# Index top-k selection: new split of the six blocks between the ScalarE sign counts and the VectorE comparison counts, with resized and retyped scratch outputs

A Trainium2 kernel in raw Bass, reviewed for correctness before it was run.

## The reference

~~~python
import jax, jax.numpy as jnp
from jax import lax
import numpy as np
D_MODEL = 1024
BATCH = 1
SEQ = 1024
DEPTH = 2
CHUNK = 64
Q_BLOCK = 128
HEAD_DIM = 64
ROT_DIM = HEAD_DIM // 4
ROPE_THETA = 500000.0
EPS = 1e-6
N_FOX_HEADS = 8
N_DSA_HEADS = 8
N_IDX_HEADS = 8
IDX_DIM = 64
TOPK_MAX = 256
FOX_W = N_FOX_HEADS * HEAD_DIM
DSA_W = N_DSA_HEADS * HEAD_DIM
EVEN_SIZES = (FOX_W, FOX_W, FOX_W, N_FOX_HEADS,
              DSA_W, HEAD_DIM, HEAD_DIM,
              N_IDX_HEADS * IDX_DIM, IDX_DIM, N_IDX_HEADS)
EVEN_IN = FOX_W * 3 + N_FOX_HEADS + DSA_W + 2 * HEAD_DIM + N_IDX_HEADS * IDX_DIM + IDX_DIM + N_IDX_HEADS
EVEN_MIX = FOX_W + DSA_W
N_SWA_HEADS = 16
N_SWA_KV = 2
WINDOW = 128
WINDOW_CHUNKS = WINDOW // CHUNK
ODD_SIZES = (N_SWA_HEADS * HEAD_DIM, N_SWA_KV * HEAD_DIM, N_SWA_KV * HEAD_DIM)
ODD_IN = N_SWA_HEADS * HEAD_DIM + 2 * N_SWA_KV * HEAD_DIM
ODD_MIX = N_SWA_HEADS * HEAD_DIM
D_FF = 2816
CONV_W = 3
N_EVEN = (DEPTH + 1) // 2
N_ODD = DEPTH // 2
kernel_name = 'hybrid_fox_dsa_swa_convffn'
F32 = jnp.float32
def rmsnorm(x, g):
    xf = x.astype(F32)
    y = xf * lax.rsqrt(jnp.mean(xf * xf, axis=-1, keepdims=True) + EPS)
    return (y * g.astype(F32)).astype(x.dtype)
def rope_tables(positions):
    inv_freq = ROPE_THETA ** (-jnp.arange(0, ROT_DIM, 2, dtype=F32) / ROT_DIM)
    ang = positions.astype(F32)[..., None] * inv_freq
    return jnp.cos(ang)[:, :, None, :], jnp.sin(ang)[:, :, None, :]
def partial_rope(x, cos, sin):
    half = ROT_DIM // 2
    xf = x.astype(F32)
    x1, x2, rest = xf[..., :half], xf[..., half:ROT_DIM], xf[..., ROT_DIM:]
    out = jnp.concatenate([x1 * cos - x2 * sin, x2 * cos + x1 * sin, rest], axis=-1)
    return out.astype(x.dtype)
def split_cols(t, sizes):
    return jnp.split(t, [int(o) for o in np.cumsum(sizes)[:-1]], axis=-1)
def forgetting_attention(q, k, v, log_f):
    B, S, H, D = q.shape
    nb = S // Q_BLOCK
    cum = jnp.cumsum(log_f.astype(F32), axis=1).transpose(0, 2, 1)
    kpos = jnp.arange(S)
    scale = D ** -0.5
    def block(i):
        start = i * Q_BLOCK
        qb = lax.dynamic_slice_in_dim(q, start, Q_BLOCK, axis=1)
        cq = lax.dynamic_slice_in_dim(cum, start, Q_BLOCK, axis=2)
        qpos = start + jnp.arange(Q_BLOCK)
        s = jnp.einsum('bqhd,bkhd->bhqk', qb, k, preferred_element_type=F32) * scale
        s = s + (cq[..., :, None] - cum[..., None, :])
        s = jnp.where(kpos[None, :] <= qpos[:, None], s, -jnp.inf)
        p = jax.nn.softmax(s, axis=-1)
        return jnp.einsum('bhqk,bkhd->bqhd', p.astype(v.dtype), v)
    out = lax.map(block, jnp.arange(nb))
    return out.transpose(1, 0, 2, 3, 4).reshape(B, S, H * D)
def dsa_attention(q, k, v, qi, ki, wi, topk):
    B, S, H, D = q.shape
    nb = S // Q_BLOCK
    kchunk = jnp.arange(S) // CHUNK
    scale = D ** -0.5
    gather = jax.vmap(lambda t, idx: t[idx])
    def block(i):
        start = i * Q_BLOCK
        qchunk = (start + jnp.arange(Q_BLOCK)) // CHUNK
        admissible = kchunk[None, :] <= qchunk[:, None]
        qb = lax.dynamic_slice_in_dim(q, start, Q_BLOCK, axis=1)
        qib = lax.dynamic_slice_in_dim(qi, start, Q_BLOCK, axis=1)
        wib = lax.dynamic_slice_in_dim(wi, start, Q_BLOCK, axis=1)
        dots = jnp.einsum('bqhd,bkd->bqhk', qib, ki, preferred_element_type=F32)
        iscore = jnp.einsum('bqhk,bqh->bqk', jax.nn.relu(dots), wib.astype(F32))
        iscore = jnp.where(admissible[None], iscore, -jnp.inf)
        _, sel = lax.top_k(iscore, topk)
        valid = (sel // CHUNK) <= qchunk[None, :, None]
        k_sel = gather(k, sel)
        v_sel = gather(v, sel)
        s = jnp.einsum('bqhd,bqkd->bhqk', qb, k_sel, preferred_element_type=F32) * scale
        s = jnp.where(valid[:, None], s, -jnp.inf)
        p = jax.nn.softmax(s, axis=-1)
        return jnp.einsum('bhqk,bqkd->bqhd', p.astype(v.dtype), v_sel)
    out = lax.map(block, jnp.arange(nb))
    return out.transpose(1, 0, 2, 3, 4).reshape(B, S, H * D)
def swa_sink_attention(q, k, v, sinks):
    B, S, Hq, D = q.shape
    Hkv = k.shape[2]
    G = Hq // Hkv
    nc = S // CHUNK
    pad = WINDOW_CHUNKS - 1
    qc = q.reshape(B, nc, CHUNK, Hkv, G, D)
    kpad = jnp.pad(k.reshape(B, nc, CHUNK, Hkv, D), ((0, 0), (pad, 0), (0, 0), (0, 0), (0, 0)))
    vpad = jnp.pad(v.reshape(B, nc, CHUNK, Hkv, D), ((0, 0), (pad, 0), (0, 0), (0, 0), (0, 0)))
    kb = jnp.concatenate([kpad[:, j:j + nc] for j in range(WINDOW_CHUNKS)], axis=2)
    vb = jnp.concatenate([vpad[:, j:j + nc] for j in range(WINDOW_CHUNKS)], axis=2)
    key_chunk = jnp.arange(nc)[:, None] - pad + jnp.arange(WINDOW_CHUNKS * CHUNK)[None, :] // CHUNK
    valid = key_chunk >= 0
    s = jnp.einsum('bcqhgd,bckhd->bchgqk', qc, kb, preferred_element_type=F32) * (D ** -0.5)
    s = jnp.where(valid[None, :, None, None, None, :], s, -jnp.inf)
    sink = sinks.astype(F32).reshape(1, 1, Hkv, G, 1, 1)
    m = jnp.maximum(jnp.max(s, axis=-1, keepdims=True), sink)
    e = jnp.exp(s - m)
    p = e / (jnp.sum(e, axis=-1, keepdims=True) + jnp.exp(sink - m))
    out = jnp.einsum('bchgqk,bckhd->bcqhgd', p.astype(v.dtype), vb)
    return out.reshape(B, S, Hq * D)
def even_mixer(h, w_in, b_forget, w_out, cos, sin, topk):
    B, S, _ = h.shape
    fq, fk, fv, flog, dq, dk, dv, iq, ik, iw = split_cols(h @ w_in, EVEN_SIZES)
    log_f = jax.nn.log_sigmoid((flog + b_forget).astype(F32))
    fox = forgetting_attention(fq.reshape(B, S, N_FOX_HEADS, HEAD_DIM),
                               fk.reshape(B, S, N_FOX_HEADS, HEAD_DIM),
                               fv.reshape(B, S, N_FOX_HEADS, HEAD_DIM), log_f)
    dq = partial_rope(dq.reshape(B, S, N_DSA_HEADS, HEAD_DIM), cos, sin)
    dk = partial_rope(dk[:, :, None, :], cos, sin)[:, :, 0]
    iq = partial_rope(iq.reshape(B, S, N_IDX_HEADS, IDX_DIM), cos, sin)
    ik = partial_rope(ik[:, :, None, :], cos, sin)[:, :, 0]
    iw = iw * (N_IDX_HEADS ** -0.5)
    dsa = dsa_attention(dq, dk, dv, iq, ik, iw, topk)
    return jnp.concatenate([fox, dsa], axis=-1) @ w_out
def odd_mixer(h, w_qkv, sinks, w_out, cos, sin):
    B, S, _ = h.shape
    q, k, v = split_cols(h @ w_qkv, ODD_SIZES)
    q = partial_rope(q.reshape(B, S, N_SWA_HEADS, HEAD_DIM), cos, sin)
    k = partial_rope(k.reshape(B, S, N_SWA_KV, HEAD_DIM), cos, sin)
    v = v.reshape(B, S, N_SWA_KV, HEAD_DIM)
    return swa_sink_attention(q, k, v, sinks) @ w_out
def conv_ffn(h, w_in, conv_w, conv_b, w_out):
    u = h @ w_in
    C = u.shape[-1]
    u = lax.conv_general_dilated(u, conv_w[:, None, :], window_strides=(1,),
                                 padding=[(CONV_W - 1, 0)],
                                 dimension_numbers=('NWC', 'WIO', 'NWC'),
                                 feature_group_count=C) + conv_b
    gate, val = jnp.split(u, 2, axis=-1)
    return (jax.nn.gelu(gate, approximate=True) * val) @ w_out
def setup_inputs(seed: int = 0) -> dict:
    key = jax.random.key(seed)
    ks = jax.random.split(key, 16)
    n = jax.random.normal
    x = n(ks[0], (BATCH, SEQ, D_MODEL), F32)
    positions = (jax.random.randint(ks[1], (BATCH, 1), 0, 4096)
                 + jnp.arange(SEQ)[None, :]).astype(jnp.int32)
    norm_gains = 1.0 + 0.05 * n(ks[2], (DEPTH, 4, D_MODEL), F32)
    even_w_in = n(ks[3], (N_EVEN, D_MODEL, EVEN_IN), F32) * D_MODEL ** -0.5
    even_b_forget = 3.0 + 0.5 * n(ks[4], (N_EVEN, N_FOX_HEADS), F32)
    even_w_out = n(ks[5], (N_EVEN, EVEN_MIX, D_MODEL), F32) * EVEN_MIX ** -0.5
    odd_w_qkv = n(ks[6], (N_ODD, D_MODEL, ODD_IN), F32) * D_MODEL ** -0.5
    odd_sinks = 0.5 * n(ks[7], (N_ODD, N_SWA_HEADS), F32)
    odd_w_out = n(ks[8], (N_ODD, ODD_MIX, D_MODEL), F32) * ODD_MIX ** -0.5
    ffn_w_in = n(ks[9], (DEPTH, D_MODEL, 2 * D_FF), F32) * D_MODEL ** -0.5
    ffn_conv_w = n(ks[10], (DEPTH, CONV_W, 2 * D_FF), F32) * CONV_W ** -0.5
    ffn_conv_b = 0.01 * n(ks[11], (DEPTH, 2 * D_FF), F32)
    ffn_w_out = n(ks[12], (DEPTH, D_FF, D_MODEL), F32) * D_FF ** -0.5
    return {'x': x, 'positions': positions, 'norm_gains': norm_gains,
            'even_w_in': even_w_in, 'even_b_forget': even_b_forget, 'even_w_out': even_w_out,
            'odd_w_qkv': odd_w_qkv, 'odd_sinks': odd_sinks, 'odd_w_out': odd_w_out,
            'ffn_w_in': ffn_w_in, 'ffn_conv_w': ffn_conv_w, 'ffn_conv_b': ffn_conv_b,
            'ffn_w_out': ffn_w_out}
def reference(x, positions, norm_gains, even_w_in, even_b_forget, even_w_out,
              odd_w_qkv, odd_sinks, odd_w_out, ffn_w_in, ffn_conv_w, ffn_conv_b, ffn_w_out):
    S = x.shape[1]
    topk = min(TOPK_MAX, S // 4)
    cos, sin = rope_tables(positions)
    for layer in range(DEPTH):
        g = norm_gains[layer]
        h = rmsnorm(x, g[0])
        if layer % 2 == 0:
            j = layer // 2
            mix = even_mixer(h, even_w_in[j], even_b_forget[j], even_w_out[j], cos, sin, topk)
        else:
            j = layer // 2
            mix = odd_mixer(h, odd_w_qkv[j], odd_sinks[j], odd_w_out[j], cos, sin)
        x = x + rmsnorm(mix, g[1])
        h = rmsnorm(x, g[2])
        x = x + rmsnorm(conv_ffn(h, ffn_w_in[layer], ffn_conv_w[layer], ffn_conv_b[layer],
                                 ffn_w_out[layer]), g[3])
    return x
_drawn_inputs = setup_inputs
def setup_inputs(seed=0):
    import zlib
    import numpy as np
    out = dict(_drawn_inputs(seed))
    spreads = {}
    factors = {'odd_sinks': 8.0, 'ffn_conv_b': 4.343}
    for name, (base, spread) in spreads.items():
        noise = np.random.default_rng([zlib.crc32(name.encode()), seed]).standard_normal(out[name].shape)
        drawn = base * np.exp(spread * noise) if base else spread * noise
        out[name] = __import__('jax').numpy.asarray(drawn.astype(out[name].dtype))
    for name, factor in factors.items():
        out[name] = (out[name] * factor).astype(out[name].dtype)
    return out
~~~

## The kernel before

This version passed the check below.

Parts that the change does not touch are left out, as marked.

~~~python
from contextlib import ExitStack
import numpy as np
import concourse.bass as bass
from concourse import mybir
F32 = mybir.dt.float32
F32R = mybir.dt.float32r
BF16 = mybir.dt.bfloat16
I32 = mybir.dt.int32
U32 = mybir.dt.uint32
ALU = mybir.AluOpType
ACT = mybir.ActivationFunctionType
AX = mybir.AxisListType
P = 128
T = 1024
D = 1024
KT = D // P
TB = T // P
HALF = 512
HD = 64
CHUNK = 64
ROT = HD // 4
ROPE_THETA = 500000.0
EPS = 1e-6
TOPK = 256
NH = 8
DFF = 2816
FT = DFF // P
NGROUP = FT // 2
BIG = 1e30
VW = HD + 1
C_FQ, C_FV, C_FLOG, C_DQ, C_DK, C_DV, C_IQ, C_IK, C_IW = 0, 1024, 1536, 1544, 2056, 2120, 2184, 2696, 2760
C_OQ, C_OK, C_OV = 0, 1024, 1152
K_ID, K_ROT, K_TRI, K_SWA, K_DSA1, K_CHUNK = 0, 128, 256, 384, 640, 768
K_FREQ, K_EPS, K_ONE, K_NROW, K_BIT, K_END = 896, 897, 898, 899, 908, 940
# ... lines 35 to 56 left out
WIDTH = [(b + 1) * P for b in range(TB)]
PACK = [sum(WIDTH[2:b]) for b in range(TB)]
packed = lambda b: slice(PACK[b], PACK[b] + WIDTH[b])
class Stage:
    used = []
# ... lines 62 to 67 left out
    def sb(self, name, shape, dt=F32, side="left"):
        return self.ctx.enter_context(self.nc.sbuf_tensor(f"{self.name}_{name}", shape, dt, side=side))
    def ps(self, name, shape):
        return self.ctx.enter_context(self.nc.psum_tensor(f"{self.name}_{name}", shape, F32))
    def sem(self, name):
        Stage.used.append(self.nc.alloc_semaphore(f"{self.name}_{name}"))
# ... lines 74 to 104 left out
LAST_STEPS = in_order(
# ... lines 106 to 111 left out
class FrontWeights:
    N_KEY, N_MISC, N_IQ, N_FQK, N_DQ, N_FV = 0, 1, 2, 6, 14, 18
    N_ALL = N_FV + 4
    FV_AT = (2, 3, 0, 1)
    EARLY = 2
    def __init__(self, st, w):
        self.raw = [st.sb(f"raw{s}", [P, KT, P], side="right") for s in range(2)]
        self.w_hi, self.w_lo = st.sb("w_hi", [P, 4, KT, P], F32R, side="right"), st.sb("w_lo", [P, 4, KT, P], F32R, side="right")
        self.prod = [st.ps(f"prod{s}", [P, T]) for s in range(2)]
        self.w_in = [st.sem(f"w_in{s}") for s in range(2)]
# ... lines 122 to 152 left out
def setup_stage(nc, g, x, positions, norm_gains, conv_w, conv_b, b_forget, consts, gain, act, fw):
    with Stage(nc, "setup") as st:
        xin = st.sb("xin", [P, TB, D])
        h = st.sb("h", [P, 2, D])
        junk = st.sb("junk", [P, D], BF16)
        grow = st.sb("grow", [P, D])
        rows = st.sb("rows", [88, 4, P])
# ... lines 160 to 172 left out
        with nc.Block() as block:
# ... lines 174 to 203 left out
            def _(sc):
# ... lines 205 to 208 left out
                def root(b):
                    sc.wait_ge(x_in[b], 16)
                    if b:
                        sc.wait_ge(sq_done, b)
                    sc.activation(junk[:], xin[:, b, :], ACT.Square, accum_out=ss[:, b:b + 1]).then_inc(sq_done, 1)
                    sc.wait_ge(sq_done, b + 1)
                    sc.activation(std[:, b:b + 1], ss[:, b:b + 1], ACT.Sqrt, bias=g.const[:, K_EPS:K_EPS + 1],
# ... lines 216 to 315 left out
def even_front_stage(nc, g, fw, act, fqk, dq, fv, kk, dv, iw, isc, packs, select, rounds):
    N_KEY, N_MISC, N_IQ, N_FQK, N_DQ, N_FV = fw.N_KEY, fw.N_MISC, fw.N_IQ, fw.N_FQK, fw.N_DQ, fw.N_FV
    ROPED = [N_KEY] + [N_IQ + i for i in range(4)] + [N_DQ + i for i in range(4)]
    BLOCKS = range(2, TB)
    NB = len(BLOCKS)
    steps = [(h, b) for h in range(NH) for b in BLOCKS]
    PER = 2 * NB
    FIRST_DOTS = 4
# ... lines 324 to 326 left out
    RELS = len(rel)
# ... lines 328 to 340 left out
    with Stage(nc, "front") as st:
# ... lines 342 to 350 left out
        H = [slice(h * HALF, (h + 1) * HALF) for h in range(2)]
# ... lines 352 to 368 left out
        with nc.Block() as block:
# ... lines 370 to 378 left out
            def _(sc):
# ... lines 380 to 400 left out
                def relu(n):
                    b = steps[n][1]
                    sc.wait_ge(dots_done, n + 1)
                    if n >= RELS:
                        sc.wait_ge(summed, n - RELS + 1)
                    sc.activation(rel[n % RELS][:, 0:WIDTH[b]], bank("dots", n)[:, 0:WIDTH[b]], ACT.Relu).then_inc(rel_done, 1)
                hi(2)
                hi(3)
# ... lines 409 to 459 left out
            def _(pe):
# ... lines 461 to 472 left out
                def dots(n):
# ... lines 474 to 476 left out
                    wait_bank(pe, "dots", n)
                    for c in range(0, WIDTH[b], HALF):
                        e = min(WIDTH[b], c + HALF)
                        mm = packed_scores(pe, bank("dots", n)[:, c:e], qp[h % 4][:, b * P:(b + 1) * P], k_hi[:, c:e], k_lo[:, c:e])
                    mm.then_inc(dots_done, 1)
# ... lines 482 to 527 left out
            def _(dve):
# ... lines 529 to 562 left out
                def forget_cumulation():
                    n = [0]
                    def link(ins):
                        n[0] += 1
                        ins.then_inc(forget_step, 1)
                        dve.wait_ge(forget_step, n[0])
                    z, a, ones = misc[0:NH, :], forget, isc[0:NH, 0:T]
                    link(dve.memset(ones, 1.0))
                    link(dve.tensor_scalar(z, z, g.bf[:, 0:1], None, ALU.add))
# ... lines 572 to 578 left out
                def add_score(n):
                    h, b = steps[n]
                    o, s, weight = isc[:, packed(b)], rel[n % RELS][:, 0:WIDTH[b]], iw[:, b, h:h + 1]
                    dve.wait_ge(rel_done, n + 1)
                    if h == 0:
# ... lines 584 to 616 left out
FIRST_ROPED = 13
SIGNS_BY_TILE = (0, 2, 4, 6, 8, 10, 12, 14, 16, 18, 20)
EARLY_ROUNDS = 29
KB = 1024
class OddFront:
    N_KEY, N_V, N_Q, N_ALL = 0, 1, 2, 10
    ROPED = [0] + [2 + i for i in range(8)]
    COLUMN = [C_OK, C_OV] + [C_OQ + P * i for i in range(8)]
    PAIRS, ROWS = 4, 8
    NG = 4 * TB
    LAST_SLOT = 4 * TB + 4
    EARLY = 2
    def __init__(self, nc, g, st, base, act, new_act, w, sinks, early, w_mix, mix_rows, x_src, x_mid, gains, ps, stats, x_in, x_out, gain_in,
# ... lines 630 to 635 left out
        self.mixed, self.summed, self.h_ready = mixed, summed, h_ready
        def at(nm, shape, dt, offset):
            return nc.alloc_sbuf_tensor_at(f"odd_{nm}", shape, dt, offset=offset)
        K = base
        self.mhi = [at(f"mhi{k}", [P, D], F32R, K + 4 * KB * k) for k in range(KT)]
        self.mraw = [at(f"mraw{k}", [P, D], F32, K + 32 * KB + 4 * KB * k) for k in range(KT)]
        self.mlo = [at(f"mlo{k}", [P, D], F32R, K + 32 * KB + 4 * KB * k) for k in range(KT)]
        W = K + 64 * KB
# ... lines 644 to 653 left out
        self.h = at("h", [P, D], F32, W + 20 * KB)
        self.junk = at("junk", [P, D], BF16, W + 24 * KB)
        k_at = K + 90 * KB + 512
        self.k_hi = [at(f"k_hi{i}", [P, T], F32R, k_at + 4 * KB * i) for i in range(2)]
# ... lines 658 to 755 left out
    def scalar(self, sc, split_w):
        N_KEY, N_V, N_Q, N_ALL, NG = self.N_KEY, self.N_V, self.N_Q, self.N_ALL, self.NG
# ... lines 758 to 820 left out
        def first(b):
            sc.wait_ge(self.y_taken, b + 1)
            if b:
                sc.wait_ge(self.sq2, b)
            sc.activation(self.junk[:], self.t[:], ACT.Square, accum_out=self.ss[0][:, b:b + 1]).then_inc(self.sq1, 1)
        def second(b):
            sc.wait_ge(self.summed, b + 1)
            sc.dma_start(self.x_mid.rearrange("(b p) d -> b p d", p=P)[b], self.x[:]).then_inc(self.x_out[b % 2], 16)
            sc.wait_ge(self.sq1, b + 1)
            sc.activation(self.junk[:], self.x[:], ACT.Square, accum_out=self.ss[1][:, b:b + 1]).then_inc(self.sq2, 1)
        hi(2)
        take(N_KEY)
# ... lines 833 to 891 left out
    def tensor(self, pe):
        N_KEY, N_V, N_Q, N_ALL, NG = self.N_KEY, self.N_V, self.N_Q, self.N_ALL, self.NG
        act, ident = self.act, self.g.const[:, K_ID:K_ID + P]
        H = [slice(h * HALF, (h + 1) * HALF) for h in range(2)]
# ... lines 896 to 981 left out
                              [self.mlo[k][:, h] for h in H], k == 0, k == KT - 1)
            mm.then_inc(self.y_done, 1)
        for n in range(N_ALL):
            project(n)
        scores(0)
        rot(N_ALL - 1)
        for n in range(self.LAST_SLOT + 1):
            if n + 1 < NG:
                scores(n + 1)
            if n < NG:
                turn(n)
            dense = self.dense_of(n)
            if dense:
                mix(dense[0], dense[1])
            if 1 <= n <= NG:
                values(n - 1)
            if dense:
                mix(dense[0], dense[1] + 1)
            self.turn_parts(pe, n)
    def turn_parts(self, pe, n):
        ident = self.g.const[:, K_ID:K_ID + P]
        for kind, i in self.slot_uses(n):
            b, half = divmod(i, 2)
            at = [x[:2] for x in self.uses].index((kind, i))
            if at:
                was, j = self.uses[at - 1][:2]
                pe.wait_ge(self.o_lo_done if was == "o" else self.h_lo_done, j + 1)
            else:
                pe.wait_ge(self.rope_done, len(self.ROPED))
            if kind == "o":
                pe.wait_ge(self.O_taken, 4 * b + 2 * half + 2)
                into = self.U.rearrange("p (j s c q) -> p j c s q", j=2, s=2, c=2)
                for j in range(2):
                    for c in range(2):
                        mm = pe.transpose(into[:, j, c], self.o[:, c, 4 * half + 2 * j:4 * half + 2 * j + 2, :].rearrange("p a b -> p (a b)"), ident)
                mm.then_inc(self.o_turned, 1)
            else:
                pe.wait_ge(self.h_ready, b + 1)
                for k in range(4):
                    mm = pe.transpose(self.U[:, k * P:(k + 1) * P], self.h[:, (4 * half + k) * P:(4 * half + k + 1) * P], ident)
                mm.then_inc(self.h_turned, 1)
    def vector(self, dve):
        N_KEY, N_V, N_Q, N_ALL, NG, g = self.N_KEY, self.N_V, self.N_Q, self.N_ALL, self.NG, self.g
        def rope(n):
            r, dst, bank = self.ROPED.index(n) + 1, self.dest(n)[:], self.rot_bank(n)[:]
            dve.wait_ge(self.rot_done, r)
            dve.tensor_tensor(dst, dst, g.cos[:], ALU.mult).then_inc(self.cos_done, 1)
            dve.tensor_tensor(bank, bank, g.sin[:], ALU.mult).then_inc(self.sin_done, 1)
            dve.wait_ge(self.cos_done, r)
            dve.wait_ge(self.sin_done, r)
            dve.tensor_tensor(dst, dst, bank, ALU.add).then_inc(self.rope_done, 1)
        def pack_keys():
            dve.wait_ge(self.key_hi, 4)
            for kv in range(2):
                own = slice(HD * kv, HD * kv + HD)
                for r in range(2):
                    dve.tensor_tensor(self.k_lo[kv][HD * r:HD * r + HD, :], self.dest(N_KEY)[own, :], self.k_hi[kv][own, :].bitcast(F32),
                                      ALU.subtract).then_inc(self.key_lo, 1)
        def pack_queries(n):
            for h in range(2):
                for r in range(2):
                    dve.wait_ge(self.q_hi, 4 * (n - N_Q) + 2 * h + r + 1)
                    q, x = self.pack_views(n, h, r)
                    pack_lo(dve, q, x, r).then_inc(self.q_lo, 1)
        def greatest(n):
            kv, c = self.where(n)
            dve.wait_ge(self.S_ready, n + 1)
            dve.tensor_reduce(self.mx[:, n % self.ROWS, :], self.S[n % 2].rearrange("p (u k) -> p u k", u=self.PAIRS)[:, :, 0:self.keys_of(c)],
                              AX.X, ALU.max).then_inc(self.mx_ready, 1)
            dve.wait_ge(self.mx_ready, n + 1)
            dve.scalar_tensor_tensor(out=self.nbias[:, n % self.ROWS, :], in0=self.mx[:, n % self.ROWS, :], scalar=-0.125,
                                     in1=self.nsink[:, self.PAIRS * kv:self.PAIRS * kv + self.PAIRS], op0=ALU.mult, op1=ALU.min).then_inc(self.nb_ready, 1)
            dve.wait_ge(self.nb_ready, n + 1)
            if n >= self.ROWS:
                dve.wait_ge(self.es_done, n - self.ROWS + 1)
            dve.tensor_tensor(self.arg[:, n % self.ROWS, :], self.nbias[:, n % self.ROWS, :],
                              self.nsink[:, self.PAIRS * kv:self.PAIRS * kv + self.PAIRS], ALU.subtract).then_inc(self.arg_ready, 1)
        def normalise(n):
            kv, c = self.where(n)
            sums = self.O[:, 0:self.PAIRS * VW].rearrange("p (u c) -> p u c", c=VW)
            one = lambda x: x[:, n % self.ROWS, :].rearrange("p (u c) -> p u c", c=1)
            dve.wait_ge(self.O_ready, n + 1)
            dve.wait_ge(self.es_done, n + 1)
            dve.tensor_tensor(one(self.den), sums[:, :, HD:VW], one(self.es), ALU.add).then_inc(self.den_ready, 1)
            dve.wait_ge(self.den_ready, n + 1)
            dve.reciprocal(self.inv[:, n % self.ROWS, :], self.den[:, n % self.ROWS, :]).then_inc(self.inv_ready, 1)
            dve.wait_ge(self.inv_ready, n + 1)
            if n >= 4:
                dve.wait_ge(self.o_turned, 2 * (n // 4 - 1) + kv + 1)
            dve.tensor_tensor(self.o[:, c % 2, 4 * kv:4 * kv + 4, :], sums[:, :, 0:HD], one(self.inv).to_broadcast([P, self.PAIRS, HD]),
                              ALU.mult).then_inc(self.O_taken, 1)
        def part_lo(kind, i):
            u = self.U.rearrange("p (k q) -> p k q", k=4)
            if kind == "o":
                dve.wait_ge(self.o_hi_done, i + 1)
                dve.tensor_tensor(self.o_part(self.o_lo, i), u, self.o_part(self.o_hi, i).bitcast(F32), ALU.subtract).then_inc(self.o_lo_done, 1)
            else:
                dve.wait_ge(self.h_hi_done, i + 1)
                dve.tensor_tensor(self.h_part(self.new_act.lo, i), u, self.h_part(self.new_act.hi, i).bitcast(F32), ALU.subtract).then_inc(self.h_lo_done, 1)
        def first(b):
            if b == 0:
                dve.wait_ge(self.gain_in, 32)
            dve.wait_ge(self.iv1, b + 1)
            dve.scalar_tensor_tensor(out=self.t[:], in0=self.t[:], scalar=self.rstd[0][:, b:b + 1], in1=self.g1[:],
                                     op0=ALU.mult, op1=ALU.mult).then_inc(self.mixed, 1)
            dve.wait_ge(self.mixed, b + 1)
            dve.wait_ge(self.x_in[b % 2], 16 * (b // 2 + 1))
            dve.tensor_tensor(self.x[:], self.x[:], self.t[:], ALU.add).then_inc(self.summed, 1)
        def second(b):
            dve.wait_ge(self.iv2, b + 1)
            if b:
                dve.wait_ge(self.h_turned, 2 * b)
            dve.scalar_tensor_tensor(out=self.h[:], in0=self.x[:], scalar=self.rstd[1][:, b:b + 1], in1=self.g2[:],
                                     op0=ALU.mult, op1=ALU.mult).then_inc(self.h_ready, 1)
        rope(N_KEY)
        pack_keys()
        for i, v in enumerate((self.v_even, self.v_odd)):
            blocks = TB - i
            dve.wait_ge(self.v_turned, i + 1)
            dve.tensor_copy(v[:, :, :, 0:HD], self.aux[1 - i][:, 0:blocks * P].rearrange("p (b h d) -> p b h d", b=blocks, h=2)).then_inc(self.v_taken, 1)
        dve.wait_ge(self.sink_in, 16)
        for s in range(2):
            half = slice(HD * s, HD * s + HD)
            dve.tensor_scalar(self.nsink[half, :], self.sink[half, :, s], -1.0, None, ALU.mult).then_inc(self.sink_ready, 1)
        for n in range(N_Q, N_ALL - 1):
            rope(n)
            if n > N_Q:
                pack_queries(n - 1)
        pack_queries(N_ALL - 2)
        dve.wait_ge(self.sink_ready, 2)
        greatest(0)
        rope(N_ALL - 1)
        for n in range(self.LAST_SLOT + 11):
            if n + 1 < NG:
                greatest(n + 1)
            if n == 0:
                pack_queries(N_ALL - 1)
            if n:
                for kind, i in self.slot_uses(n - 1):
                    part_lo(kind, i)
            if n >= 10 and n % 4 == 2 and n // 4 - 2 < TB:
                first(n // 4 - 2)
            if n >= 11 and n % 4 == 3 and n // 4 - 2 < TB:
                second(n // 4 - 2)
            if 1 <= n <= NG:
                normalise(n - 1)
class Selection:
    ROUNDS = 31
    ORDER = (7, 2, 6, 3, 5, 4)
    BLOCKS = range(2, TB)
    BY_SIGN = (7, 6, 5)
    BY_COUNT = (4, 2, 3)
    def __init__(self, st, g, isc):
        nb = TB - 2
        self.g, self.isc, self.nb, self.n = g, isc, nb, 0
        self.rank = self.eq = None
        self.junk = [st.sb(f"junk{i}", [P, w], BF16, side="right") for i, w in enumerate((T, WIDTH[4]))]
        self.cnt, self.need, self.sgn, self.ok = (st.sb(x, [P, nb], side="right") for x in ("cnt", "need", "sgn", "ok"))
        self.need_early, self.minus = (st.sb(x, [P, nb], side="right") for x in ("need_early", "minus"))
        self.cand, self.upd = (st.sb(x, [P, nb], U32, side="right") for x in ("cand", "upd"))
        self.done, self.minus_ready, self.signed = st.sem("select_step"), st.sem("minus_ready"), st.sem("signed")
    def step(self, ins):
        self.n += 1
        ins.then_inc(self.done, 1)
    def settle(self, dve):
        dve.wait_ge(self.done, self.n)
    def bit(self, r):
        return self.g.const[:, K_BIT + r:K_BIT + r + 1].bitcast(U32)
    def count(self, dve, b, threshold):
        c = b - 2
        if b not in self.ORDER[:2]:
            dve.wait_ge(self.done, self.n - 1)
        self.step(dve.tensor_scalar(self.junk[0 if b > 4 else 1][:, 0:WIDTH[b]], self.isc[:, packed(b)], threshold, 0.0,
                                    ALU.is_ge, ALU.add, accum_out=self.cnt[:, c:c + 1]))
    def hide(self, dve):
        for b in self.BLOCKS:
            e = PACK[b] + WIDTH[b]
            self.step(dve.memset(self.isc[0:CHUNK, e - CHUNK:e], -BIG))
    def flip(self, dve):
        for b in self.BLOCKS:
            s = self.isc[:, packed(b)]
            self.step(dve.tensor_scalar(s, s, self.sgn[:, b - 2:b - 1], None, ALU.mult))
        self.settle(dve)
        self.hide(dve)
        self.settle(dve)
    def start(self, dve):
        pos = self.ok
        self.step(dve.memset(self.cand[:], 1 << 30))
        for b in self.ORDER:
            self.count(dve, b, 0.0)
        self.settle(dve)
        self.step(dve.tensor_scalar(pos[:], self.cnt[:], float(TOPK), None, ALU.is_ge))
        self.settle(dve)
        self.step(dve.tensor_scalar(self.sgn[:], pos[:], 2.0, -1.0, ALU.mult, ALU.add))
        nneg = self.g.const[:, K_NROW + 2:K_NROW + TB]
        self.step(dve.tensor_scalar(self.need[:], nneg, -1.0, float(TOPK), ALU.mult, ALU.add))
        self.settle(dve)
        self.step(dve.tensor_tensor(self.need[:], self.need[:], pos[:], ALU.mult))
        self.settle(dve)
        self.step(dve.tensor_tensor(self.need[:], self.need[:], nneg, ALU.add))
        self.flip(dve)
    def early_needs(self, dve):
        self.settle(dve)
        self.step(dve.tensor_copy(self.need_early[:], self.need[:]))
        self.settle(dve)
        for b in self.BY_SIGN:
            c = b - 2
            self.step(dve.tensor_scalar(self.need_early[:, c:c + 1], self.need[:, c:c + 1], 2.0, -float(WIDTH[b]), ALU.mult, ALU.add))
    def early_counts(self, dve, r):
        self.settle(dve)
        if r >= 1:
            dve.wait_ge(self.signed, 3 * r)
        dve.tensor_scalar(self.minus[:], self.cand[:].bitcast(F32), -1.0, None, ALU.mult).then_inc(self.minus_ready, 1)
        for i, b in enumerate(self.BY_COUNT):
            c = b - 2
            if i:
                self.settle(dve)
            self.step(dve.tensor_scalar(self.junk[1][:, 0:WIDTH[b]], self.isc[:, packed(b)],
                                        self.cand[:, c:c + 1].bitcast(F32), 0.0, ALU.is_ge, ALU.add, accum_out=self.cnt[:, c:c + 1]))
    def early_decide(self, dve, r):
        dve.wait_ge(self.signed, 3 * (r + 1))
        self.decide(dve, r, self.need_early)
    def sign_round(self, act, r):
        act.wait_ge(self.minus_ready, r + 1)
        for i, b in enumerate(self.BY_SIGN):
            c = b - 2
            if r or i:
                act.wait_ge(self.signed, 3 * r + i)
            act.activation(self.junk[0][:, 0:WIDTH[b]], self.isc[:, packed(b)], ACT.Sign, bias=self.minus[:, c:c + 1],
                           accum_out=self.cnt[:, c:c + 1]).then_inc(self.signed, 1)
    def count_candidate(self, dve, b):
        if b == self.ORDER[0]:
            self.settle(dve)
        self.count(dve, b, self.cand[:, b - 2:b - 1].bitcast(F32))
    def decide(self, dve, r, need):
        self.settle(dve)
        self.step(dve.tensor_tensor(self.ok[:], self.cnt[:], need[:], ALU.is_lt))
        self.settle(dve)
        self.step(dve.tensor_scalar(self.upd[:], self.ok[:], self.bit(r), None, ALU.mult))
        self.settle(dve)
        self.step(dve.scalar_tensor_tensor(out=self.cand[:], in0=self.cand[:], scalar=self.bit(r + 1), in1=self.upd[:],
                                           op0=ALU.bitwise_or, op1=ALU.bitwise_xor))
    def next_number(self, dve, i):
        if i == 0:
            self.settle(dve)
            self.step(dve.scalar_tensor_tensor(out=self.minus[:], in0=self.cand[:].bitcast(F32), scalar=float(0.6 * 2.0 ** -23),
                                               in1=self.cand[:].bitcast(F32), op0=ALU.mult, op1=ALU.add))
            self.settle(dve)
        elif i <= 6:
            b = self.ORDER[i - 1]
            self.count(dve, b, self.minus[:, b - 2:b - 1])
        else:
            cand = self.cand[:].bitcast(F32)
            self.settle(dve)
            self.step(dve.tensor_tensor(self.ok[:], self.cnt[:], self.need[:], ALU.is_ge))
            self.step(dve.tensor_tensor(self.minus[:], self.minus[:], cand, ALU.subtract))
            self.settle(dve)
            self.step(dve.tensor_tensor(self.minus[:], self.minus[:], self.ok[:], ALU.mult))
            self.settle(dve)
            self.step(dve.tensor_tensor(self.minus[:], self.minus[:], cand, ALU.add))
    def restore(self, dve):
        self.settle(dve)
        self.flip(dve)
        self.step(dve.tensor_tensor(self.sgn[:], self.sgn[:], self.minus[:], ALU.mult))
    def finish(self, dve, b, i):
        c, w = b - 2, slice(0, WIDTH[b])
        s, t, eq, rank = self.isc[:, packed(b)], self.sgn[:, b - 2:b - 1], self.eq[:, w], self.rank[:, w]
        left = self.ok[:, c:c + 1]
        self.settle(dve)
        if i == 0:
            self.step(dve.tensor_scalar(eq, s, t, None, ALU.is_equal))
        elif i == 1:
            self.step(dve.tensor_scalar(s, s, t, 0.0, ALU.is_gt, ALU.add, accum_out=self.cnt[:, c:c + 1]))
        elif i == 2:
            self.step(dve.tensor_tensor_scan(rank, eq, eq, 0.0, ALU.add, ALU.max))
        elif i == 3:
            self.step(dve.tensor_scalar(left, self.cnt[:, c:c + 1], -1.0, float(TOPK), ALU.mult, ALU.add))
        elif i == 4:
            self.step(dve.scalar_tensor_tensor(out=eq, in0=rank, scalar=left, in1=eq, op0=ALU.is_le, op1=ALU.mult))
        elif i == 5:
            self.step(dve.tensor_tensor(s, s, eq, ALU.add))
        else:
            self.step(dve.tensor_scalar(s, s, BIG, -BIG, ALU.mult, ALU.add))
    def late_chores(self, rounds):
        return 7 * rounds + 8 + 1 + 7 * self.nb
    def late_chore(self, dve, i, rounds):
        r, k = divmod(i, 7)
        if r < rounds:
            if k < 6:
                self.count_candidate(dve, self.ORDER[k])
            else:
                self.decide(dve, self.ROUNDS - rounds + r, self.need)
        elif i < 7 * rounds + 8:
            self.next_number(dve, i - 7 * rounds)
        elif i == 7 * rounds + 8:
            self.restore(dve)
        else:
            b, k = divmod(i - 7 * rounds - 9, 7)
            self.finish(dve, b + 2, k)
def causal_stage(nc, g, name, heads, keys, key_rows, steps, o_tm, forget=False, select=None, rounds=0):
    parts = [(n, c, min(x["nk"], c + HALF)) for n, x in enumerate(steps) for c in range(0, x["nk"], HALF)]
    N, NPARTS = len(steps), len(parts)
    first = [next(j for j, p in enumerate(parts) if p[0] == n) for n in range(N)]
    last = [j - 1 for j in first[1:]] + [NPARTS - 1]
    RING, AHEAD, EXP_AHEAD, NP, ROWS, GRP = 3, 5, 3, 6, 8, 4
    BEHIND, PT = 2, 4
    HEADS = len(heads)
    by_dve = [not forget and c > 0 for n, c, e in parts]
    dve_upto = [sum(by_dve[:j + 1]) for j in range(NPARTS)]
    with Stage(nc, name) as st:
        S = [st.ps(f"S{s}", [P, HALF]) for s in range(RING)]
        TR = [st.ps(f"TR{s}", [P, HALF]) for s in range(RING)]
        O = [st.ps(f"O{s}", [P, 512]) for s in range(2)]
        prob = st.sb("prob", [P, NP, T])
        pT = st.sb("probT", [P, PT, HALF])
        low = st.sb("low", [P, ROWS, 2])
        rs = st.sb("rs", [P, ROWS])
        q = [st.sb(f"q{s}", [P, T], F32R) for s in range(2)]
        nkeys = 2 if keys is None else len(keys)
        k_hi = [st.sb(f"k_hi{s}", [P, T], F32R) for s in range(nkeys)]
        k_lo = [st.sb(f"k_lo{s}", [P, T], F32R) for s in range(nkeys)]
        S_ready, S_taken, exp_done, T_ready = (st.sem(x) for x in ("S_ready", "S_taken", "exp_done", "T_ready"))
        copied_act, copied_dve, summed, rs_ready, O_taken = (st.sem(x) for x in ("copied_act", "copied_dve", "summed", "rs_ready", "O_taken"))
# ... lines 1305 to 1485 left out
def trunk_stage(nc, g, name, layer, act, w_mix, mix_rows, w_in, w_out, gains, x_src, x_mid, x_dst, onward, ps, odd_mixer=None, ahead=None, heads=None):
    PLAIN = 3
    NT_UP = 2 * PLAIN
    NS = FT - PLAIN
    NP = 7 * NS
    A11, S2, S1, S3, A12, S4, A22 = range(7)
    DT = FT // 2
    NQ = 7 * DT
    P1, P7, P6, P4, P5, P2, P3 = range(7)
    WHOLE = 5
    MIX_PIECES = len(mix_rows(0))
    MIX_ROWS = P // MIX_PIECES
    MIX_LOADS = 0 if odd_mixer else 2 * MIX_PIECES
    base = -(-nc.sbuf_base // 32) * 32
    ends = [base]
    def at(nm, shape, dt, offset):
        t = nc.alloc_sbuf_tensor_at(f"{name}_{nm}", shape, dt, offset=offset)
        size = int(np.prod(shape[1:])) * (2 if dt == BF16 else 4)
        ends[0] = max(ends[0], offset + size)
        return t
    if odd_mixer:
        G, SMALL, RING, Y, RAW = base, base + 90 * KB, base + 90 * KB + 512, base + 114 * KB + 512, base + 122 * KB + 512
        odd_input, act = act, act_halves(nc, "odd_act", base + 130 * KB + 512)
    else:
        RING, RAW, Y, G = base, base + 24 * KB, base + 32 * KB, base + 40 * KB
        SMALL = base + 128 * KB
    HALF_OF = act.offset
# ... lines 1513 to 1516 left out
    QUARTER = KT // 2
# ... lines 1518 to 1526 left out
    NW, NB = len(w_slots), 8
# ... lines 1528 to 1537 left out
    class Norm:
        def __init__(self, nm, rows, ring, th):
            self.g1, self.g2 = at(f"g1{nm}", [P, D], F32, rows), at(f"g2{nm}", [P, D], F32, rows + 4 * KB)
            self.x = [at(f"x{i}{nm}", [P, D], F32, ring + 4 * KB * i) for i in range(2)]
            self.junk = at(f"junk{nm}", [P, D], BF16, ring + 8 * KB)
            self.h = [at(f"h{i}{nm}", [P, D], F32, th + 4 * KB * i) for i in range(2)]
    R = HALF_OF
# ... lines 1545 to 1547 left out
    A_AT, B_AT = (3, 5, 1), (4, 0, 2)
# ... lines 1549 to 1553 left out
    NR = 4
# ... lines 1555 to 1567 left out
    H = [slice(h * HALF, (h + 1) * HALF) for h in range(2)]
# ... lines 1569 to 1575 left out
    with Stage(nc, name) as st:
# ... lines 1577 to 1611 left out
        FIRST_STEPS = in_order("heads0 mix0 heads1 mix1 heads2 heads3 mix2 heads4 heads5 mix3 heads6 heads7 mix4 mix5 mix6 mix7")
# ... lines 1613 to 1615 left out
        MIXES = 0 if odd else TB
# ... lines 1617 to 1620 left out
        Y_AT, X_AT = (5, 6, 7, 0), (2, 1, 3, 4)
        TURN_AT = [5, 6, 7, 0] + [5, 6, 7] * 4
# ... lines 1623 to 1648 left out
        NEAR = [0, 1, 2, 3, DT, DT + 1, 4, DT + 2, 5, DT + 3] + [i for q in range(NR, DT) for i in ((q + 2, DT + q) if q + 2 < DT else (DT + q,))]
# ... lines 1650 to 1685 left out
        with nc.Block() as block:
# ... lines 1687 to 1826 left out
            def _(sc):
                def first(n, src):
                    sc.wait_ge(mix_ready, n + 1)
                    sc.activation(n_mid.junk[:], src[:], ACT.Square, accum_out=ss1[:, n:n + 1]).then_inc(sq1, 1)
                    sc.wait_ge(sq1, n + 1)
                    sc.activation(std1[:, n:n + 1], ss1[:, n:n + 1], ACT.Sqrt, bias=g.const[:, K_EPS:K_EPS + 1],
# ... lines 1833 to 1836 left out
                def second(n):
                    store_x(n)
                    sc.activation(n_mid.junk[:], n_mid.x[n % 2][:], ACT.Square, accum_out=ss2[:, n:n + 1]).then_inc(sq2, 1)
                    sc.wait_ge(sq2, n + 1)
                    sc.activation(std2[:, n:n + 1], ss2[:, n:n + 1], ACT.Sqrt, bias=g.const[:, K_EPS:K_EPS + 1],
# ... lines 1842 to 1891 left out
                def part_square(b):
                    sc.wait_ge(o11_done, b + 1)
                    sc.activation(n_out.junk[:, H[0]], c11[:, b, :], ACT.Square, accum_out=ss1[:, b:b + 1]).then_inc(part_sq, 1)
                    sc.wait_ge(part_sq, b + 1)
                def out_first(b):
# ... lines 1897 to 1903 left out
                    else:
                        sc.wait_ge(o12_done, b - TB // 2 + 1)
                        sc.wait_ge(part_ready, 1)
                        src, shift = out_bank(P3, b - TB // 2), std1[:, b - TB // 2:b - TB // 2 + 1]
                    sc.activation(n_out.junk[:] if b < TB // 2 else n_out.junk[:, H[0]], src, ACT.Square, accum_out=ss1[:, n:n + 1]).then_inc(out_sq1, 1)
                    sc.wait_ge(out_sq1, b + 1)
                    sc.activation(std1[:, n:n + 1], ss1[:, n:n + 1], ACT.Sqrt, bias=shift, scale=1.0 / D).then_inc(out_rt1, 1)
                def out_second(b):
# ... lines 1912 to 1914 left out
                    if not onward:
                        return
                    sc.activation(n_out.junk[:], n_out.x[n % 2][:], ACT.Square, accum_out=ss2[:, n:n + 1]).then_inc(out_sq2, 1)
                    sc.wait_ge(out_sq2, b + 1)
                    sc.activation(std2[:, n:n + 1], ss2[:, n:n + 1], ACT.Sqrt, bias=g.const[:, K_EPS:K_EPS + 1],
# ... lines 1920 to 2541 left out
def build(nc, x, positions, norm_gains, even_w_in, even_b_forget, even_w_out, odd_w_qkv, odd_sinks, odd_w_out,
# ... lines 2543 to 2547 left out
    with Stage(nc, "main") as st:
# ... lines 2549 to 2553 left out
        g.negc_dram = nc.dram_tensor("negc_dram", [NH, T], F32).ap()
        g.gated_dram = nc.dram_tensor("gated_dram", [FT, P, T], F32).ap()
        g.turn_dram = nc.dram_tensor("turn_dram", [2, ROT // 2, T], F32).ap()
        x_mid = nc.dram_tensor("x_mid", [T, D], F32).ap()
        x_odd = nc.dram_tensor("x_odd", [T, D], F32).ap()
        const, TRI, CH = g.const, K_TRI, K_CHUNK
        row = lambda l, n: norm_gains[l, n:n + 1, :]
        def halves_of(scope, side):
            return Halves(*([scope.sb(f"{p}{h}", [P, KT, HALF], F32R, side=side) for h in range(2)] for p in ("hi", "lo")))
        o = Stage(nc, "o")
        bias = Stage(nc, "sel")
        isc = bias.sb("isc", [P, PACK[-1] + WIDTH[-1]], side="right")
        select = Selection(bias, g, isc)
        eh = Stage(nc, "e_h")
        act = halves_of(eh, "right")
        wring = Stage(nc, "wring")
        fw = FrontWeights(wring, even_w_in[0])
        setup_stage(nc, g, x, positions, norm_gains, ffn_conv_w, ffn_conv_b, even_b_forget, consts, row(0, 0), act, fw)
        with Stage(nc, "even") as ev:
# ... lines 2573 to 2583 left out
            early = EARLY_ROUNDS
            even_front_stage(nc, g, fw, act, fqk, dq, fv, kk, dv, iw, isc, (qp, k_hi, k_lo), select, early)
            wring.__exit__(None, None, None)
            eh.__exit__(None, None, None)
            o_fox = o.sb("o_fox", [P, TB, D // 2], side="right")
            steps = [dict(h=h, b=b, nk=(b + 1) * P, col=h * HD, v=lambda kt, h=h: fv[:, kt, h, :])
                     for h in range(NH) for b in range(TB)]
            heads = [(fqk[:, h // 2, :], h % 2, fqk[:, 4 + h // 2, :]) for h in range(NH)]
            causal_stage(nc, g, "fox", heads, None, None, steps, o_fox, forget=True, select=select, rounds=select.ROUNDS - early)
            dsa_bias = lambda b: (const[:, K_CHUNK:K_CHUNK + P] if b == 0 else const[:, K_DSA1:K_DSA1 + 2 * P] if b == 1
                                  else isc[:, packed(b)])
            steps = [dict(h=h, b=b, nk=(b + 1) * P, col=h * HD, v=lambda kt: dv[:, kt, :],
                          bias=dsa_bias(b))
                     for h in range(NH) for b in range(TB)]
            heads = [(dq[:, h // 2, :], h % 2, 0) for h in range(NH)]
            o_dsa = o.sb("o_dsa", [P, TB, D // 2], side="right")
            causal_stage(nc, g, "dsa", heads, [kk[HD:P, :]], [slice(HD, P)], steps, o_dsa)
        with Stage(nc, "rest") as rs:
# ... lines 2602 to 2614 left out
_INS = ['x', 'positions', 'norm_gains', 'even_w_in', 'even_b_forget', 'even_w_out', 'odd_w_qkv', 'odd_sinks',
        'odd_w_out', 'ffn_w_in', 'ffn_conv_w', 'ffn_conv_b', 'ffn_w_out']
def kernel(**inputs):
# ... lines 2618 to 2622 left out
    args = [nc.dram_tensor(n, a.shape, mybir.dt.from_np(a.dtype), kind="ExternalInput").ap() for n, a in arrays.items()]
    out = nc.dram_tensor("out_x", (1, T, D), F32, kind="ExternalOutput").ap()
# ... lines 2625 to 2627 left out
~~~

## The change

The early selection rounds count, for six query blocks, how many index scores reach a candidate threshold. ScalarE counts three blocks by summing signs and VectorE counts the other three by comparison. The change moves block 5 to VectorE and block 2 to ScalarE, to rebalance the work per round. The throwaway output of the VectorE comparisons only holds zeros and ones, so `junk1` becomes uint8, which lets it widen to block 5 while taking less SBUF.

~~~diff
--- before.py
+++ after.py
@@ -1128,15 +1128,15 @@
 class Selection:
     ROUNDS = 31
     ORDER = (7, 2, 6, 3, 5, 4)
     BLOCKS = range(2, TB)
-    BY_SIGN = (7, 6, 5)
-    BY_COUNT = (4, 2, 3)
+    BY_SIGN = (7, 6, 2)
+    BY_COUNT = (5, 4, 3)
     def __init__(self, st, g, isc):
         nb = TB - 2
         self.g, self.isc, self.nb, self.n = g, isc, nb, 0
         self.rank = self.eq = None
-        self.junk = [st.sb(f"junk{i}", [P, w], BF16, side="right") for i, w in enumerate((T, WIDTH[4]))]
+        self.junk = [st.sb("junk0", [P, T], BF16, side="right"), st.sb("junk1", [P, WIDTH[5]], mybir.dt.uint8, side="right")]
         self.cnt, self.need, self.sgn, self.ok = (st.sb(x, [P, nb], side="right") for x in ("cnt", "need", "sgn", "ok"))
         self.need_early, self.minus = (st.sb(x, [P, nb], side="right") for x in ("need_early", "minus"))
         self.cand, self.upd = (st.sb(x, [P, nb], U32, side="right") for x in ("cand", "upd"))
         self.done, self.minus_ready, self.signed = st.sem("select_step"), st.sem("minus_ready"), st.sem("signed")
@@ -1150,9 +1150,9 @@
     def count(self, dve, b, threshold):
         c = b - 2
         if b not in self.ORDER[:2]:
             dve.wait_ge(self.done, self.n - 1)
-        self.step(dve.tensor_scalar(self.junk[0 if b > 4 else 1][:, 0:WIDTH[b]], self.isc[:, packed(b)], threshold, 0.0,
+        self.step(dve.tensor_scalar(self.junk[0 if b > 5 else 1][:, 0:WIDTH[b]], self.isc[:, packed(b)], threshold, 0.0,
                                     ALU.is_ge, ALU.add, accum_out=self.cnt[:, c:c + 1]))
     def hide(self, dve):
         for b in self.BLOCKS:
             e = PACK[b] + WIDTH[b]
~~~

## The check

The check is the build for the chip, then a run in the instruction-level simulator with its race detector on. The run must end, and the outputs must be finite and agree with the reference within bounds. The ways it can end:

A. it passes
B. a data race: two accesses to the same memory (SBUF, PSUM or DRAM) that nothing orders, a PSUM bank conflict among them
C. a semaphore race: a wait that different increments can meet, or an increment or clear that is not ordered with a wait and can change what the wait sees
D. deadlock or hang: instructions wait on each other for ever, whether the build finds the cycle, the simulator stops, or the run times out
E. NaN or inf turns up in an output or on the way
F. wrong values: finite, but they differ from the reference by more than the check allows
G. a read of memory that was never written or still holds another tile's data, or an access out of bounds
H. the build refuses the kernel: no space, an operand or instruction that the hardware rules do not allow, or a check of the builder such as low-precision accumulation
I. the chip stops the program with an error

## The review, before the run

**Partition of the blocks.** `BY_SIGN = (7, 6, 2)` and `BY_COUNT = (5, 4, 3)` still cover 2..7 once each. Every column of `cnt` therefore has exactly one writer per early round.

**Semaphore counts.** There are still three sign activations per round. `signed` reaches 3(r+1), which matches `early_decide`, and the `3 * r` wait before `minus` is rewritten still holds. `minus_ready` rises by one per round as before.

**Needs.** `early_needs` walks `BY_SIGN`, so block 2 gets 2·need − 384 and block 5 keeps the plain need. Sign gives 0 on equality, which can reject one bit wrongly at a tie. `next_number` repairs one ulp afterwards, as it already did for blocks 7, 6 and 5.

**Early rounds, scratch.** ScalarE writes only `junk[0]`, and block 2 needs 384 of its 1024 columns. VectorE writes only `junk[1]`, at most 768 wide, which equals `WIDTH[5]`. Between the three VectorE counts, `if i: self.settle(dve)` waits for the previous one. This path is safe.

**Space and dtype.** `junk1` shrinks from 1280 to 768 bytes per partition. Zeros and ones are exact in uint8, and `accum_out` remains fp32 `cnt`. The remaining doubt is whether the builder accepts uint8 beside an accumulator, and nothing shown forbids it.

**The ordered counts, least trusted.** `count` serves `start`, the late rounds and `next_number`, all in `ORDER = (7, 2, 6, 3, 5, 4)`. Its only protection is `dve.wait_ge(self.done, self.n - 1)`, skipped for blocks 7 and 2. That wait leaves the immediately preceding step in flight. It is enough only if neighbours in `ORDER` use different scratch buffers.

Before the change the buffers ran 0, 1, 0, 1, 0, 1. With `self.junk[0 if b > 5 else 1]` they run 0, 1, 0, 1, 1, 1.

Take `start`, with `done` at m after the `cand` memset is issued:

- Block 7 is m+1 (junk0) and block 2 is m+2 (junk1).
- Block 6 waits for m+1, so block 7 is finished, and becomes m+3 (junk0).
- Block 3 waits for m+2, so block 2 is finished, and becomes m+4 (junk1).
- Block 5 waits for m+3. Block 3, step m+4, may still be writing `junk1[:, 0:512]` while block 5 writes `junk1[:, 0:768]`. They overlap on 512 bytes per partition with no order.
- Block 4 waits for m+4. Block 5, step m+5, is still open, and both write `junk1[:, 0:640]`.

Both accesses are on VectorE, but issue order on one engine is not completion. The Trainium skill's page "VectorE: DVE Perf Modes" says that the drain between VectorE operations is not a data-visibility fence.

The code treats write-after-write on scratch as needing a wait. `early_counts` settles between counts whose only shared output is `junk[1]`. `sign_round` waits on `signed` between activations that share only `junk[0]`. The passing version also kept strict alternation in `count`.

Nobody reads `junk`, so the values would come out right. A race detector still sees two unordered writes to the same bytes. `start` issues the six counts back to back, so no other step can hide the overlap. The pattern returns in `late_chore` and `next_number`.

The repair is to reorder `ORDER` or the buffer map so that neighbours differ, or to wait on `self.n` when they share a buffer. With two blocks on junk0 and four on junk1, full alternation is impossible, so at least one full wait is needed.

Chances: A 7%, B 85%, C 1%, D 1%, E 0.5%, F 1.5%, G 0.5%, H 3%, I 0.5%.

Forecast: B

## The result

The version failed with a data race.

~~~text
RaceCondition: Single-core race (core 0)
WRITE(sel_junk1) without proper synchronization with prior op WRITE(sel_junk1) which is DVE instruction #130, but this WRITE is only synchronized with DVE instructions through #129.
Prior Instruction I-2546 : DVE TensorScalarPtr wait:S[sel_select_step]>=9 out=[dt.uint8@sel_junk1_set:[[768, 128], [1, 512]], dt.float32@sel_cnt_set+1:[[6, 128], [1, 1]]] in=[dt.float32@sel_isc_set+384:[[4224, 128], [1, 512]], 0, 0] op0=AluOpType.is_ge reverse0=False op1=AluOpType.add reverse1=False apply_transpose=False is_tensor_scalar_addr=False is_scalar_tensor_tensor=False is_tensor_tensor_scan=False negate_second_output=False  update:S[sel_select_step]++1
Current Instruction I-2548 : DVE TensorScalarPtr wait:S[sel_select_step]>=10 out=[dt.uint8@sel_junk1_set:[[768, 128], [1, 768]], dt.float32@sel_cnt_set+3:[[6, 128], [1, 1]]] in=[dt.float32@sel_isc_set+1536:[[4224, 128], [1, 768]], 0, 0] op0=AluOpType.is_ge reverse0=False op1=AluOpType.add reverse1=False apply_transpose=False is_tensor_scalar_addr=False is_scalar_tensor_tensor=False is_tensor_tensor_scan=False negate_second_output=False  update:S[sel_select_step]++1
~~~

## The repair

A later version passed the same check. Against the failing version:

~~~diff
--- before.py
+++ after.py
@@ -1145,19 +1145,19 @@
         ins.then_inc(self.done, 1)
     def settle(self, dve):
         dve.wait_ge(self.done, self.n)
     def bit(self, r):
         return self.g.const[:, K_BIT + r:K_BIT + r + 1].bitcast(U32)
     def count(self, dve, b, threshold):
         c = b - 2
         if b not in self.ORDER[:2]:
             dve.wait_ge(self.done, self.n - 1)
-        self.step(dve.tensor_scalar(self.junk[0 if b > 5 else 1][:, 0:WIDTH[b]], self.isc[:, packed(b)], threshold, 0.0,
+        self.step(dve.tensor_scalar(self.junk[0 if b > 4 else 1][:, 0:WIDTH[b]], self.isc[:, packed(b)], threshold, 0.0,
                                     ALU.is_ge, ALU.add, accum_out=self.cnt[:, c:c + 1]))
     def hide(self, dve):
         for b in self.BLOCKS:
             e = PACK[b] + WIDTH[b]
             self.step(dve.memset(self.isc[0:CHUNK, e - CHUNK:e], -BIG))
     def flip(self, dve):
         for b in self.BLOCKS:
             s = self.isc[:, packed(b)]
             self.step(dve.tensor_scalar(s, s, self.sgn[:, b - 2:b - 1], None, ALU.mult))
~~~

## Why

The race comes from one expression in `count`, taken together with the order in which blocks are counted. `start` runs `for b in self.ORDER:` with `ORDER = (7, 2, 6, 3, 5, 4)`. For every block except 7 and 2, the only guard is `dve.wait_ge(self.done, self.n - 1)`.

`self.n` is the number of steps issued so far. Waiting for `self.n - 1` therefore leaves the most recent step open and retires only those before it. That is safe for the scratch output only if a count and the one just before it write different buffers.

Before the change, `0 if b > 4 else 1` gave buffers 0, 1, 0, 1, 0, 1 along `ORDER`. With `0 if b > 5 else 1` block 5 moves to `junk[1]`, and the row becomes 0, 1, 0, 1, 1, 1. Blocks 3, 5 and 4 now follow one another on the same buffer.

The message fits `start` number by number.

- The prior instruction writes 512 columns of `sel_junk1` and `sel_cnt` column 1, which is block 3.
- The current one writes 768 columns and column 3, which is block 5.
- Both take a literal 0 as threshold, as in `self.count(dve, b, 0.0)`. The late rounds and `next_number` pass an SBUF operand instead.
- Let the `cand` memset be step m. Blocks 7, 2, 6, 3 and 5 are steps m+1 to m+5. Block 3 waits for m+2 and block 5 for m+3.
- The printed waits are 9 and 10, so m is 7. Block 3 is step 11, and block 5 waits only for step 10, which is block 6.

This is what the tool says: the write is synchronized through DVE instruction #129, and the conflicting write is #130. The shared bytes are the first 512 of each partition's row. Both run on VectorE, and the detector does not accept issue order as completion.

By the same arithmetic block 4 would follow block 5 unordered, and the same buffer sequence returns in the late rounds and in `next_number`, though the code that interleaves those calls, and any order it adds, is left out here. The run stopped at the first report, so these further pairs are read from the code and were not run.

The repair restores `0 if b > 4 else 1` in `count` and changes nothing else. Block 5 returns to `junk[0]`, and the row alternates again. The previous count is on the other buffer, and the count two places back is retired by the `self.n - 1` wait. Blocks 7 and 2 need no such wait from each other, since they use different buffers. `start` has no earlier count, `count_candidate` settles before block 7, and `next_number` settles before its first count.

The order now really holds for every pair that shares a buffer, so this is a cure and not a silenced check.

`BY_SIGN = (7, 6, 2)`, `BY_COUNT = (5, 4, 3)`, the uint8 type and the `WIDTH[5]` size all stay in the passing version, so none of them is the fault. The size is still needed. `early_counts` writes block 5 into `junk[1]` directly, and there `if i: self.settle(dve)` puts a full wait between the three counts.

## On a chip

In the code shown nothing reads `junk` and each count accumulates into its own column of `cnt`, so the overlap would probably leave only mixed scratch bytes and correct counts, and only the checker objects. The Trainium skill's page "VectorE: DVE Perf Modes" measures a missing wait between two VectorE instructions as harmful for a read after a write; for two overlapping writes nothing is shown.

## The review in hindsight

The review was right, down to the pair of instructions. The deciding step was to write out the buffer for each entry of `ORDER`, "0, 1, 0, 1, 1, 1", next to the wait that leaves one step in flight. It then numbered the steps and found that block 5 waits for m+3 while block 3 is m+4. The tool's waits of 9 and 10 are m+2 and m+3 with m = 7.

One flaw lies in the suggested repair. It offers "to reorder `ORDER` or the buffer map so that neighbours differ" and then says that two blocks against four can never alternate. Reordering `ORDER` alone could therefore not have worked. The buffer map could, because `count` need not use the same scratch as `early_counts`; that is the repair that passed.

## What to carry to other kernels

When a wait trails the issue count by one, the code depends on neighbouring instructions using different buffers. After any change to the buffer choice or the order of the loop, write the buffer sequence out in issue order and look for two equal neighbours. Do this for throwaway outputs too, since the race detector reports unordered write against write on VectorE even if nobody reads the bytes. If a helper and a second path choose the same scratch separately, check each path against its own waits: here `early_counts` had a full wait and `count` did not.
